# A change to a kernel

A Trainium2 kernel in Tile. Each change is traced through the code before it is run; then its result is given, and at the end why.

## The inputs

From the reference program:

~~~python
D_MODEL = 1024
BATCH = 1
SEQ = 128
DEPTH = 2
DEC_BATCH = 1
DEC_SEQ = 512
PAST_LEN = 256
GRID_W = 64
EPS = 1e-6
N_EVEN = (DEPTH + 1) // 2
N_ODD = DEPTH // 2
SSD_HEADS = 16
SSD_HEAD_DIM = 64
D_SSD = SSD_HEADS * SSD_HEAD_DIM
SSD_GROUPS = 2
SSD_STATE = 64
SSD_CONV_W = 4
SSD_CHUNK = 128
SSD_CONV_CH = D_SSD + 2 * SSD_GROUPS * SSD_STATE
ATT_HEADS = 8
ATT_HALF_DIM = 64
ATT_V_DIM = 2 * ATT_HALF_DIM
D_ATT = ATT_HEADS * ATT_V_DIM
Q_BLOCK = 128
ROPE_THETA = 10000.0
AXIS_ROT_DIM = ATT_HALF_DIM // 2
D_RNN = 1024
RNN_BLOCKS = 16
RNN_BLOCK_W = D_RNN // RNN_BLOCKS
RNN_CONV_W = 4
RG_C = 8.0
D_FF = 2816
FFN_CONV_W = 3
D_IN_EVEN = D_SSD + SSD_CONV_CH + 2 * SSD_HEADS + 3 * D_ATT
D_IN_ODD = 2 * D_RNN
kernel_name = 'hybrid_ssd_diffattn_rglru_dit_step'
~~~

The reference program's inputs, by name, type and shape:

~~~text
x_prompt: float32 [1, 128, 1024]
x_sample: float32 [1, 512, 1024]
c: float32 [1, 1024]
cache_attn_k: float32 [1, 1, 256, 8, 2, 64]
cache_attn_v: float32 [1, 1, 256, 8, 128]
state_ssd_fwd: float32 [1, 1, 16, 64, 64]
state_ssd_bwd: float32 [1, 1, 16, 64, 64]
state_lru_fwd: float32 [1, 1, 1024]
state_lru_bwd: float32 [1, 1, 1024]
c_ctx: float32 [1024]
w_mod: float32 [2, 1024, 6144]
b_mod: float32 [2, 6144]
norm_mix_g: float32 [2, 1024]
norm_ffn_g: float32 [2, 1024]
ssd_attn_w_in: float32 [1, 1024, 5408]
ssd_conv_w: float32 [1, 4, 1280]
ssd_conv_b: float32 [1, 1280]
ssd_a_log: float32 [1, 2, 16]
ssd_dt_bias: float32 [1, 2, 16]
ssd_d: float32 [1, 16]
ssd_norm_g: float32 [1, 1024]
diff_lambda: float32 [1, 4, 64]
diff_norm_g: float32 [1, 128]
ssd_attn_w_out: float32 [1, 2048, 1024]
lru_w_in: float32 [1, 1024, 2048]
lru_conv_w: float32 [1, 4, 1024]
lru_conv_b: float32 [1, 1024]
lru_wa: float32 [1, 2, 16, 64, 64]
lru_ba: float32 [1, 2, 1024]
lru_wx: float32 [1, 2, 16, 64, 64]
lru_bx: float32 [1, 2, 1024]
lru_lambda: float32 [1, 2, 1024]
lru_w_out: float32 [1, 1024, 1024]
ffn_w_up: float32 [2, 1024, 5632]
ffn_conv_w: float32 [2, 3, 5632]
ffn_conv_b: float32 [2, 5632]
ffn_w_down: float32 [2, 2816, 1024]
final_norm_g: float32 [1024]
~~~

## The kernel

This version passes the check below. Parts that the changes do not touch are left out, as marked.

~~~python
import heapq
import math
from contextlib import ExitStack
import concourse.bass as bass
import concourse.tile as tile
from concourse import mybir
from concourse._compat import with_exitstack
F32 = mybir.dt.float32
F32R = mybir.dt.float32r
AF = mybir.ActivationFunctionType
OP = mybir.AluOpType
AX = mybir.AxisListType.X
D = 1024
KD = D // 128
NP = 128
NS = 512
GAP = 4
S0 = NP + GAP
NT = S0 + NS
NT2 = NT // 2
HALF = 322
OFF = 512 - HALF
EPS = 1e-6
D_FF = 2816
NF = D_FF // 128
HEADS = 8
PAST = 256
SWAP16 = list(range(16, 32)) + list(range(16))
CHUNKS = [(0, NP)] + [(S0 + 128 * i, S0 + 128 * (i + 1)) for i in range(NS // 128)]
STREAMS = ((0, slice(0, NP)), (1, slice(S0, NT)))
# ... lines 31 to 45 stand in the diff
    pass
class Weights:
    def __init__(self, nc, pool, items):
        self.nc, self.pool, self.items = nc, pool, items
        self.loaded = self.freed = self.queued = self.next = 0
        self.raw, self.parts, self.pieces = {}, {}, []
        self.n_raw, self.n_part, self.n_sum = 3, 3, 4
        self.n_w = self.n_s = 0
        self.sums = self.over = None
        self.limit = len(items)
    def pump(self):
        while self.loaded < min(len(self.items), self.freed + self.n_raw, self.limit):
            ap, kt, w, _ = self.items[self.loaded]
# ... lines 59 to 62 left out
    def split(self, pool, src, tag, bufs, low):
        kt, w = src.shape[1:]
        n = 1024 if tag == "w" else NT
        hi, lo = (pool.tile([128, n], F32R, name=tag + p, tag=tag + p, bufs=bufs)[:, :kt * w].rearrange(
# ... lines 67 to 70 left out
    def block(self, i):
        raw = self.raw.pop(i)
        if self.items[i][3] == "held":
            hi, lo = (self.over.tile(list(raw.shape), F32R, name=f"{p}{i}") for p in ("hi", "lo"))
# ... lines 75 to 91 left out
    def ahead(self, n=100):
        self.pump()
        for _ in range(n):
# ... lines 95 to 119 left out
    def get(self):
        if self.next not in self.parts:
            self.ahead()
        p = self.parts.pop(self.next)
        self.next += 1
        return p
# ... lines 126 to 130 left out
    def done(self, w=1, s=0):
        self.n_w -= w
        self.n_s -= s
class Mods:
# ... lines 135 to 138 left out
        self.n_first, self.first = 0, None
# ... lines 140 to 157 left out
    def step(self):
        self.flush()
        if self.next < len(self.todo):
            self.todo[self.next][1](self.raw.pop(self.next))
            self.next += 1
            self.pump()
@with_exitstack
def tile_hybrid_step(ctx: ExitStack, tc: tile.TileContext, a, o):
# ... lines 166 to 170 left out
    const = ctx.enter_context(tc.tile_pool(name="const", bufs=1))
    keep = ctx.enter_context(tc.tile_pool(name="keep", bufs=1))
    wpool = ctx.enter_context(tc.tile_pool(name="weights", bufs=1))
    dpool = ctx.enter_context(tc.tile_pool(name="scratch", bufs=1, space=bass.MemoryType.DRAM))
    ident = const.tile([128, 128], F32, name="ident")
    tri = const.tile([128, 2, 128], F32, name="tri")
# ... lines 177 to 184 stand in the diff
    k.sq = keep.tile([128, NT], F32, name="sq")
    PAR = []
    def rows(name, ap, n):
        PAR.append((name, ap, n))
# ... lines 189 to 211 left out
    rows("g_fin", vec(a["final_norm_g"]), 8)
    total = sum(n for _, _, n in PAR)
    nblk = (total + 127) // 128
    PC = const.tile([128, nblk * 128], F32, name="PC")
    pcol = {}
    def par(name, i=0, n=1):
# ... lines 218 to 224 stand in the diff
        nc.scalar.copy(t[:, NP:S0], zeros[:, :GAP])
    modc = [const.tile([128, 2, 48], F32, name=f"modc{l}") for l in range(2)]
    acol = [[const.tile([128, 2, KD], F32, name=f"acol{l}{w}") for w in range(2)] for l in range(2)]
    scp = const.tile([128, KD, 32], F32, name="scp")
    acc_pool = ctx.enter_context(tc.tile_pool(name="acc", bufs=1))
    def fma(out, in0, scalar, in1, op0=OP.mult, op1=OP.add, **kw):
        nc.vector.scalar_tensor_tensor(out, in0, scalar, in1, op0=op0, op1=op1, **kw)
    def make_mod(l, part, kt, half=None):
# ... lines 233 to 253 left out
        def finish(acc):
# ... lines 255 to 263 left out
            if part in (1, 4):
                g = par(("g_mix" if part == 1 else "g_ffn") + str(l), 2 * j0, n)
                for s in range(2):
                    fma(acol[l][part // 4][:, s, 2 * j0:2 * j0 + n], modc[l][:, s, i0:i0 + n], 1.0, g,
                        op0=OP.add, op1=OP.mult)
        return run
# ... lines 270 to 275 stand in the diff
            for half in range(2) for part in (1, 0) for kt in range(KD)]
    n_first = len(todo)
    todo += [(map_rows(l, part, kt, 0, 1024), make_mod(l, part, kt))
             for l in range(2) for part in range(6) if l or part > 1 for kt in range(KD)]
    mctx = ExitStack()
    M = Mods(nc, mctx.enter_context(tc.tile_pool(name="maps", bufs=1, side="right")), todo)
    M.n_first = n_first
    w_in = a["ssd_attn_w_in"][0]
    w_out = a["ssd_attn_w_out"][0]
# ... lines 285 to 289 left out
    for what, t in plan:
        add_w(w_in, 0, 8, (1024 if what == "x" else 0) + 128 * t)
    for h in range(HEADS):
        for b in (2336, 3360, 4384):
# ... lines 294 to 300 stand in the diff
        up, dn = a["ffn_w_up"][l], a["ffn_w_down"][l]
        base = 0
        starts = []
        for n in FF_CHUNKS:
            starts.append(base)
            base += n
        def ups(c, j0, j1):
# ... lines 308 to 316 stand in the diff
                downs(c - 1)
            ups(c, early(c), n)
        downs(len(FF_CHUNKS) - 1, True)
# ... lines 320 to 330 stand in the diff
    def after(n, f):
        heapq.heappush(k.events, (k.clock + n, k.count, f))
        k.count += 1
    def tick(n=1):
        k.clock += n
        while k.events and k.events[0][0] <= k.clock:
            heapq.heappop(k.events)[2]()
        for e in list(k.bg):
            e[1] -= n
            while e[1] <= 0:
                try:
                    e[1] += next(e[0])
                except StopIteration:
                    k.bg.remove(e)
                    break
# ... lines 346 to 349 left out
    def until(cond):
        while not cond():
            assert k.bg or k.events
            tick(1)
    def drain(*es):
        until(lambda: not any(e in k.bg for e in es))
    def mm3(ps, w, x, c0, c1, p0, start, stop):
        (whi, wlo), (xhi, xlo) = w, x
        nc.tensor.matmul(ps[:whi.shape[-1], p0:p0 + c1 - c0], whi, xhi[:, c0:c1], start=start, stop=False)
        nc.tensor.matmul(ps[:whi.shape[-1], p0:p0 + c1 - c0], whi, xlo[:, c0:c1], start=False, stop=False)
        nc.tensor.matmul(ps[:whi.shape[-1], p0:p0 + c1 - c0], wlo, xhi[:, c0:c1], start=False, stop=stop)
    def wk(w, kt):
        return w[0][:, kt], w[1][:, kt]
    def wide():
        return k.psum.tile([128, 1024], F32, name="wide", tag=k.wide_tag, bufs=k.wide_bufs)
    def gemm(xs, n=1, n_k=None, tail=True):
        n_k = n_k or len(xs)
        W.ahead()
        ws, ps = [], []
        for _ in range(n):
            ws.append(W.get())
            ps.append(wide())
        for kt, x in enumerate(xs):
            for w, p in zip(ws, ps):
                for c0, c1 in HALVES:
                    mm3(p, wk(w, kt), x, c0, c1, OFF + c0, kt == 0, kt == n_k - 1)
                tick(2)
        W.limit = len(items)
        W.done(n)
        M.step()
# ... lines 380 to 416 stand in the diff
        nc.scalar.copy(hi[:, n0:n1], src)
        (lo_eng or nc.vector).tensor_sub(lo[:, n0:n1], src, hi[:, n0:n1].bitcast(F32))
    def conv(pool, ps, cw, cb, ntaps, t, nt, tag, bufs):
        out = pool.tile([128, NT], F32, name=tag, tag=tag, bufs=bufs)
        conv_into(out, ps, cw, cb, ntaps, t, nt)
        return out
    def conv_into(out, ps, cw, cb, ntaps, t, nt):
        left = ntaps // 2
        nc.scalar.activation(out, ps, AF.Identity, scale=par(cw, left * nt + t), bias=par(cb, t))
        for j in range(ntaps):
            s = j - left
            if s < 0:
                fma(out[:, -s:], ps[:, :NT + s], par(cw, j * nt + t), out[:, -s:])
# ... lines 430 to 455 stand in the diff
            k.m_tags.append(tag)
# ... lines 457 to 463 stand in the diff
            c0, c1 = CHUNKS[c]
            nc.tensor.matmul(m[:, 16 * i:16 * i + 16], k.sq[:, c0:c1], ones[:, :16], start=True, stop=True)
        v = acc_pool.tile([128, 5], F32, name="msq", tag="msq", bufs=2)[:, :n]
        nc.vector.tensor_scalar(v, m[:, 0:16 * n:16], 1.0 / D, EPS, op0=OP.mult, op1=OP.add)
# ... lines 468 to 507 stand in the diff
        k.m_tags = ["m", "o"]
        k.narrow = narrow
        k.wide_tag, k.wide_bufs = ("s", 2) if narrow else ("g", 3)
    sctx = ExitStack()
    def small_loads():
        pool = sctx.enter_context(tc.tile_pool(name="state", bufs=1, side="right"))
# ... lines 514 to 544 left out
    xd = dpool.tile([128, KD, NT], F32, name="xd")
    def start():
        with ExitStack() as st:
            pool = st.enter_context(tc.tile_pool(name="p0", bufs=1))
# ... lines 549 to 591 left out
            s2 = pool.tile([128, 16], F32, name="s2")
# ... lines 593 to 596 left out
            sums = pool.tile([128, 5], F32, name="sums")
            rs = pool.tile([128, 5], F32, name="rs")
# ... lines 599 to 622 left out
                t = pool.tile([128, NT], F32, name="xs", tag="xs", bufs=2)
# ... lines 624 to 629 left out
            def blocks():
# ... lines 631 to 649 left out
    def softplus(pool, out, x, sign, n):
        t = pool.tile([128, 4, n], F32, name="sp", tag="xw", bufs=1)
        ax, e, z, p = [t[:, i] for i in range(4)]
        nc.scalar.activation(ax, x, AF.Abs)
        nc.scalar.activation(e, ax, AF.Exp, scale=-1.0)
        nc.vector.tensor_scalar(ax, e, 2.0, None, op0=OP.add)
        nc.vector.reciprocal(z, ax)
        nc.vector.tensor_mul(z, z, e)
        nc.vector.tensor_mul(ax, z, z)
        nc.vector.tensor_scalar(p, ax, 1.0 / 15, None, op0=OP.mult)
        for c in (13, 11, 9, 7, 5, 3):
            fma(p, p, 1.0 / c, ax, op0=OP.add, op1=OP.mult)
# ... lines 662 to 671 stand in the diff
                tick(1)
            evac(ps[:, :c1 - c0], c0, c1)
        W.done()
        if maps:
            M.step()
        W.ahead()
# ... lines 678 to 680 left out
        for c, (c0, c1) in enumerate(CHUNKS):
            nc.tensor.transpose(g[:, 128 * c:128 * c + 128], src[:, c0:c1], ident)
        nc.scalar.copy(T[:, :, 128 * t:128 * t + 128], g[:, :640].rearrange("p (c f) -> p c f", c=5))
    def ssd(ctx2, ps):
# ... lines 685 to 809 left out
                mm = Ms[t] = pool.tile([128, 2, 640], F32, name="M", tag="M", bufs=2)
# ... lines 811 to 890 left out
        for what, t in plan:
# ... lines 892 to 908 left out
            if what == "x":
                late = t
        drain(*jobs)
        for d, nm in enumerate(("new_ssd_fwd", "new_ssd_bwd")):
            for g in range(2):
# ... lines 914 to 920 stand in the diff
        rope = pool.tile([128, 2, NS], F32, name="rope")
        nc.sync.dma_start(rope, a["k_rope"].rearrange("p (a t) -> p a t", a=2))
        nlam, subg = k.nlam, k.subg
        def rope_split(st, f, nm):
# ... lines 925 to 930 left out
            def split():
                hi = pool.tile([128, NS], F32R, name=nm + "hi", tag=nm + "hi", bufs=2)
                lo = pool.tile([128, NS], F32R, name=nm + "lo", tag=nm + "lo", bufs=2)
# ... lines 934 to 937 left out
        def project(h):
            st = Core()
            pk = pool.tile([128, 2, 128], F32, name="pk", tag="pk", bufs=2)
            st.pv = pool.tile([128, 2, 128], F32, name="pv", tag="pv", bufs=2)
            nc.gpsimd.dma_start(pk, a["cache_attn_k"][0, 0, :, h].rearrange("(i p) c d -> p i (c d)", p=128))
            nc.gpsimd.dma_start(st.pv, a["cache_attn_v"][0, 0, :, h].rearrange("(i p) e -> p i e", p=128))
            def keys(fp):
# ... lines 945 to 949 left out
                lo = pool.tile([128, PAST], F32R, name="pklo", tag="pklo", bufs=2)
# ... lines 951 to 955 left out
            for nm in "qk":
                f = pool.tile([128, NS], F32, name="f", tag="f", bufs=2)
                fp = pool.tile([128, NP], F32, name="fp" + nm, tag="fp" + nm, bufs=2)
                def out(p, c0, c1):
                    if c0 == 0:
                        nc.scalar.copy(fp, p[:, :NP])
                        nc.scalar.copy(f[:, :c1 - S0], p[:, S0:c1])
                    else:
                        nc.scalar.copy(f[:, c0 - S0:], p)
                half_unit(H, out, False)
                until(lambda: k.scored >= h - 1)
                rope_split(st, f, nm)
                setattr(st, nm + "p", fp)
                if nm == "k":
                    after(ATT[2], lambda: keys(fp))
# ... lines 971 to 976 stand in the diff
                st.v = pool.tile([128, 5, 128], F32, name="v", tag="v", bufs=2)
                m = mtile()
                for c in range(4):
                    nc.tensor.transpose(m[:, 128 * c:128 * c + 128], f[:, CHUNKS[c][0]:CHUNKS[c][1]], ident)
                nc.scalar.copy(st.v[:, :4], m.rearrange("p (c e) -> p c e", c=4))
# ... lines 982 to 994 left out
            r = pool.tile([128, 2], F32, name="rs", tag="rs", bufs=2)
# ... lines 996 to 1001 left out
        def scores(u, c):
            st, j = sts[u[0]], u[1]
# ... lines 1004 to 1044 left out
        def grab(src, n):
            w = 128 * n
            sq = pool.tile([128, 512], F32, name="osq", tag="sw", bufs=2)
# ... lines 1048 to 1066 left out
        def attend():
            us = [[h, j] for h in range(HEADS) for j in range(5)]
            todo = {}
            for i in range(len(us) + 4):
                short = i < len(us) and us[i][1] == 4
                if i < len(us):
# ... lines 1073 to 1079 stand in the diff
                if 2 <= i < len(us) + 2:
                    u = us[i - 2]
                    values(u)
                    if u[1] == 4:
                        k.valued = u[0] + 1
                    if u[1] >= 3:
# ... lines 1086 to 1163 stand in the diff
                nc.vector.tensor_sub(y[:, L], y[:, L], y[:, R])
            def part(kt):
                split_into((t24[0][kt], t24[1][kt]), full[kt + 4], lo_eng=nc.gpsimd if kt % 2 else nc.vector)
                if kt == 3:
                    W.done(0, 2)
            def last_parts():
                for kt in range(4):
                    split_into((hhi[kt], hlo[kt]), full[kt][:, L], NT2, NT)
                for kt in range(4):
                    split_into((t3[0][kt], t3[1][kt]), full[kt][:, R], 0, NT2)
                W.done(0, 2)
            def quarter(pair, i, c):
                return [(h[:, c], lo[:, c]) for h, lo in zip(pair[0][i:i + 4], pair[1][i:i + 4])]
# ... lines 1177 to 1179 left out
            def conv_steps(out, u, t, at, then):
                cw, cb = f"ffn_cw{l}", f"ffn_cb{l}"
# ... lines 1182 to 1187 left out
            def gated(j, c, v):
                def times():
                    nc.vector.tensor_mul(c, c, v)
                def split():
                    hid[j] = [pool.tile([128, NT], F32R, name=n, tag=n, bufs=N_HID) for n in ("hidh", "hidl")]
# ... lines 1193 to 1196 left out
            def up_out(j, gate, ps):
                c = tmp()
                conv_into(c, ps, f"ffn_cw{l}", f"ffn_cb{l}", 3, j + NF * gate, 2 * NF)
                if gate:
                    gated(j, c, vals.pop(j))
                else:
                    vals[j] = c
            def up_pair(j):
# ... lines 1205 to 1220 left out
                p1 = product(a11, B11)
# ... lines 1222 to 1245 left out
            def down(c):
                js = range(ffn_starts[c], ffn_starts[c] + FF_CHUNKS[c])
                until(lambda: all(j in hid for j in js))
                xs = [hid.pop(j) for j in js]
                for n in range(8):
# ... lines 1251 to 1279 stand in the diff
                    if j >= N_PLAIN:
                        up_pair(j)
            for kt in range(4):
# ... lines 1283 to 1293 stand in the diff
                if c:
# ... lines 1295 to 1305 stand in the diff
            psum_plan(st.enter_context(tc.tile_pool(name="psl", bufs=1, space=PSUM)), False)
            out_pool = st.enter_context(tc.tile_pool(name="lasts", bufs=1))
# ... lines 1308 to 1325 stand in the diff
            def gates_in(t):
                b = bd[t % 2]
                for i, nm in enumerate(("lru_wa", "lru_wx")):
                    for s in range(2):
                        r = slice(64 * s, 64 * s + 64)
                        nc.sync.dma_start(b[r, :, i, r], a[nm][0, :, 2 * t + s].rearrange("d k j -> k d j"))
            def tmp(tag, bufs=1):
                return pool.tile([128, NT], F32, name=tag, tag=tag, bufs=bufs)
            gys = {}
            def recur(t, ps):
                xr = conv(pool, ps, "lru_cw", "lru_cb", 4, t, 8, "xr", 3)
                v = Core()
                def parts():
# ... lines 1339 to 1341 left out
                def blocks():
# ... lines 1343 to 1381 left out
                def scan(d):
# ... lines 1383 to 1388 left out
                    nc.vector.tensor_tensor_scan(t1[:, ::-1], e[:, ::-1], t2[:, ::-1], par("h1", t),
                                                 op0=OP.mult, op1=OP.add)
                    nc.vector.tensor_copy(last[:, 1, t:t + 1], t1[:, 0:1])
                    nc.gpsimd.tensor_add(hs[0][0], hs[0][0], t1)
# ... lines 1393 to 1402 stand in the diff
                    at += 2 + LRU[3 + d]
                    after(at, lambda d=d: forms(d))
                after(at + LRU[5], roots)
                after(at + LRU[5] + LRU[6], lambda: scan(0))
                after(at + LRU[5] + LRU[6], lambda: scan(1))
                after(at + LRU[5] + LRU[6] + LRU[7], gated)
            def gelu(t, ps):
                g = gys[t] = tmp("gy", 8)
                nc.scalar.activation(g, ps, AF.Square)
                c = math.sqrt(2 / math.pi)
                nc.vector.tensor_scalar(g, g, c * 0.044715, c, op0=OP.mult, op1=OP.add)
                nc.vector.tensor_mul(g, g, ps)
                after(5, lambda: nc.scalar.activation(g, g, AF.Tanh))
# ... lines 1416 to 1442 stand in the diff
            nc.vector.tensor_copy(lt, m[:16, :128])
            for d, nm in enumerate(("new_lru_fwd", "new_lru_bwd")):
                nc.scalar.dma_start(o[nm][0, 0].rearrange("(t c) -> t c", c=128), lt[8 * d:8 * d + 8])
            k.n_sqt, k.sq_tag = 3, "sqt"
# ... lines 1447 to 1452 left out
    with ExitStack() as fin:
# ... lines 1454 to 1470 left out
        def final(n, hf):
            nonlocal yt
            if n == -1:
                yt = fin.enter_context(tc.tile_pool(name="fin", bufs=1, side="right")).tile([128, 5, D], F32, name="yt")
                return
            if wait:
                to_rows(*wait.pop(0))
            if n is not None:
                c0, c1 = PARTS[hf]
                xg = k.tmp.tile([128, NT], F32, name="xg", tag=k.sq_tag, bufs=k.n_sqt)
                nc.scalar.activation(xg[:, c0:c1], X[:, n, c0:c1], AF.Copy, scale=par("g_fin", n))
                wait.append((n, hf, xg))
                return
            after(NORM[0], lambda: after(NORM[1], lambda r=rstd_cols(PART_CHUNKS[hf]): outputs(hf, r)))
            if hf:
                until(lambda: not k.events)
        ffn(1, final)
_INS = ["x_prompt", "x_sample", "c", "cache_attn_k", "cache_attn_v", "state_ssd_fwd", "state_ssd_bwd",
# ... lines 1489 to 1499 left out
    const = np.concatenate([np.eye(128), i[:, None] <= i[None, :], i[:, None] >= i[None, :]], 1).astype(np.float32)
# ... lines 1501 to 1518 left out
    given = {n: _np.ascontiguousarray(inputs[n]) for n in _INS}
# ... lines 1520 to 1529 left out
~~~

## The check

Each version is built for the chip and then run in the instruction-level simulator with its race detector on. The run must end, and the outputs must be finite and agree with the reference within bounds. A version can fail by a data race, a semaphore race, a deadlock, NaN or inf, wrong values, a read of memory that it has not written, or a refusal by the build. The simulator fills memory that was never written with NaN and refuses most reads of bytes that still belong to an earlier tile. Tile gives a tile its slot at its first write; tiles of one tag take their slots in the order in which the code first writes them, while other ready work may be reordered; a deadlock over slots is found when the kernel is built.

## Change 1, to the kernel above

~~~diff
--- before.py
+++ after.py
@@ -31,15 +31,19 @@
 HALVES = ((0, HALF), (HALF, NT))
 CUT = S0 + 256
 PARTS = ((0, CUT), (CUT, NT))
+PART_OFF = 512 - CUT
 PART_CHUNKS = ((0, 1, 2), (3, 4))
 PART_SEGS = (((0, 0, NP), (1, S0, CUT)), ((1, CUT, NT),))
-NORM = (6, 5, 4, 1)
+NORM = (4, 3, 3, 2)
 FF_CHUNKS = (3, 3, 3, 3, 3, 3, 4)
 N_PLAIN = 2
 N_HID, N_FT = 4, 5
 SUMS = (18, 10, 5)
 FFN = (4, 3, 4, 3, 4, 4)
+STEP = 28
 LRU = (9, 9, 27, 3, 10, 7, 8, 6)
+GIVE = (1, 4)
+TAIL = (5, 0, 3, 3)
 ATT = (12, 6, 7, 3, 3, 5, 0, 3, 3)
 SSD = (25, 5, 9, 1, 4, 3, 3, 5, 3, 7, 4, 2, 1, 3)
 class Core:
@@ -177,8 +181,6 @@
     ones = const.tile([128, 128], F32, name="ones")
     zeros = const.tile([128, 32], F32, name="zeros")
     expo = const.tile([128, 8], F32, name="expo")
-    eps = const.tile([128, 1], F32, name="eps")
-    root = const.tile([128, 1], F32, name="root")
     X = keep.tile([128, KD, NT], F32, name="X")
     hhi = [keep.tile([128, NT], F32R, name=f"hhi{i}") for i in range(KD)]
     hlo = [keep.tile([128, NT], F32R, name=f"hlo{i}") for i in range(KD)]
@@ -218,7 +220,6 @@
         return PC[:, pcol[name] + i:pcol[name] + i + n]
     nc.vector.memset(ones, 1.0)
     nc.vector.memset(zeros, 0.0)
-    nc.vector.memset(eps, EPS)
     nc.gpsimd.memset(expo, -0.5)
     nc.vector.memset(X[:, :, NP:S0], 0.0)
     for t in hhi + hlo:
@@ -270,6 +271,8 @@
     items = []
     def add_w(ap, r0, kt, c0, w=128, kind=None):
         items.append((ap[r0:r0 + 128 * kt, c0:c0 + w], kt, w, kind))
+    def held(n):
+        return "held" if n > 2 else None
     def map_rows(l, part, kt, c0, w):
         return a["w_mod"][l, kt * 128:(kt + 1) * 128, part * 1024 + c0:part * 1024 + c0 + w]
     todo = [(map_rows(0, part, kt, 512 * half, 512), make_mod(0, part, kt, half))
@@ -294,7 +297,7 @@
             add_w(w_in, 0, 8, b + 128 * h)
     for half in range(2):
         for n in range(8):
-            add_w(w_out, 1024 * half, 8, 128 * n)
+            add_w(w_out, 1024 * half, 8, 128 * n, kind=held(n) if half else None)
     def early(c):
         return 1 if c else FF_CHUNKS[c]
     def ffn_items(l):
@@ -308,9 +311,9 @@
             for j in range(starts[c] + j0, starts[c] + j1):
                 add_w(up, 0, 8, 128 * j, kind="pair" if j >= N_PLAIN else None)
                 add_w(up, 0, 8, D_FF + 128 * j, kind="pair" if j >= N_PLAIN else None)
-        def downs(c, held=False):
+        def downs(c, last=False):
             for n in range(8):
-                add_w(dn, 128 * starts[c], FF_CHUNKS[c], 128 * n, kind="held" if held and n > 2 else None)
+                add_w(dn, 128 * starts[c], FF_CHUNKS[c], 128 * n, kind=held(n) if last else None)
         for c, n in enumerate(FF_CHUNKS):
             ups(c, 0, early(c))
             if c:
@@ -320,11 +323,11 @@
         return starts
     ffn_starts = ffn_items(0)
     lw_in, lw_out = a["lru_w_in"][0], a["lru_w_out"][0]
-    for t in range(8):
-        add_w(lw_in, 0, 8, 1024 + 128 * t)
-        add_w(lw_in, 0, 8, 128 * t)
+    lru_order = [("x", 0), ("x", 1), ("g", 0)] + [u for t in range(1, 7) for u in (("x", t + 1), ("g", t))] + [("g", 7)]
+    for what, t in lru_order:
+        add_w(lw_in, 0, 8, 128 * t + (1024 if what == "x" else 0))
     for n in range(8):
-        add_w(lw_out, 0, 8, 128 * n, kind="held" if n > 2 else None)
+        add_w(lw_out, 0, 8, 128 * n, kind=held(n))
     ffn_items(1)
     W = Weights(nc, wpool, items)
     k.bg, k.events, k.clock, k.count = [], [], 0, 0
@@ -380,37 +383,6 @@
         if tail:
             W.ahead()
         return [p[:, OFF:OFF + NT] for p in ps]
-    def in_parts(xs, evac, then=None, width=3):
-        ws = []
-        for hf in range(2 if then else 1):
-            free = []
-            n = 0
-            while n < 8:
-                ns = range(n, min(8, n + (width if n == 0 and hf == 0 else 1)))
-                W.ahead()
-                if hf == 0:
-                    ws += [W.get() for _ in ns]
-                ps = []
-                for _ in ns:
-                    if not then:
-                        ps.append(wide())
-                    else:
-                        if not free:
-                            t = wide()
-                            free = [t[:, :512], t[:, 512:]]
-                        ps.append(free.pop(0))
-                for kt, x in enumerate(xs):
-                    for i, p in zip(ns, ps):
-                        for c0, c1 in (PARTS[hf],) if then else HALVES:
-                            mm3(p, wk(ws[i], kt), x, c0, c1, 0 if then else OFF + c0, kt == 0, kt == len(xs) - 1)
-                            tick(1)
-                if hf or not then:
-                    W.done(sum(i < 3 for i in ns))
-                for i, p in zip(ns, ps):
-                    evac(i, hf, p if then else p[:, OFF:OFF + NT])
-                n += len(ns)
-            if then:
-                then(hf)
     H = list(zip(hhi, hlo))
     def split_into(pair, src, n0=0, n1=NT, lo_eng=None):
         hi, lo = pair
@@ -430,26 +402,13 @@
             elif s > 0:
                 fma(out[:, :NT - s], ps[:, s:], par(cw, j * nt + t), out[:, :NT - s])
     def square_acc(n, c0=0, c1=NT):
-        src = X[:, n, c0:c1]
+        sq = k.sq[:, c0:c1]
         if n == 0:
-            nc.scalar.activation(k.sq[:, c0:c1], src, AF.Square)
+            nc.scalar.activation(sq, X[:, n, c0:c1], AF.Square)
         else:
             t = k.tmp.tile([128, NT], F32, name="sqt", tag=k.sq_tag, bufs=k.n_sqt)[:, c0:c1]
-            nc.scalar.activation(t, src, AF.Square)
-            nc.vector.tensor_add(k.sq[:, c0:c1], k.sq[:, c0:c1], t)
-    def rms_rows():
-        ps = wide()
-        nc.scalar.activation(root, ones[:, :1], AF.Ln)
-        nc.scalar.activation(root, root, AF.Exp)
-        t = k.tmp.tile([128, NT], F32, name="sqt", tag=k.sq_tag, bufs=k.n_sqt)
-        for c0, c1 in HALVES:
-            nc.tensor.matmul(ps[:, OFF + c0:OFF + c1], ones, k.sq[:, c0:c1], start=True, stop=False)
-        nc.scalar.activation(t, X[:, 7], AF.Square)
-        for c0, c1 in HALVES:
-            p = ps[:, OFF + c0:OFF + c1]
-            nc.tensor.matmul(p, ones, t[:, c0:c1], start=False, stop=True)
-            nc.scalar.activation(k.sq[:, c0:c1], p, AF.Ln, scale=1.0 / D, bias=eps)
-            nc.scalar.activation(k.sq[:, c0:c1], k.sq[:, c0:c1], AF.Exp, scale=-0.5)
+            nc.scalar.activation(t, X[:, n, c0:c1], AF.Square)
+            nc.vector.tensor_add(sq, sq, t)
     def mtile(tag=None):
         if tag is None:
             tag = k.m_tags.pop(0)
@@ -457,7 +416,7 @@
         return k.psum.tile([128, 512], F32, name="mt", tag=tag, bufs=1)
     def small():
         return mtile("m" if k.narrow else None)
-    def rstd_cols(chunks=range(5)):
+    def rstd_cols(chunks):
         m = mtile()
         n = len(chunks)
         for i, c in enumerate(chunks):
@@ -468,40 +427,105 @@
         r = acc_pool.tile([128, 5], F32, name="rstd", tag="rstd", bufs=2)[:, :n]
         nc.gpsimd.tensor_tensor(r, v, expo[:, :n], op=OP.pow)
         return r
-    def normed(src, A, B):
-        ts = {}
+    def rstd_rows(r, hf):
+        m = mtile()
+        for i in range(len(PART_CHUNKS[hf])):
+            nc.tensor.matmul(m[:, 128 * i:128 * i + 128], r[:, i:i + 1].to_broadcast([128, 128]), ident,
+                             start=True, stop=True)
+        at = 0
+        for _, c0, c1 in PART_SEGS[hf]:
+            nc.scalar.copy(k.sq[:, c0:c1], m[:, at:at + c1 - c0])
+            at += c1 - c0
+    def norm_part(hf, l, which, keep=None, at=NORM):
+        box, ts = Core(), {}
+        k.fresh[hf] = False
+        segs = PART_SEGS[hf]
+        def cols():
+            box.r = rstd_cols(PART_CHUNKS[hf])
         def low(kt):
-            t = ts.pop(kt)
-            if kt % 2 or not B:
-                (nc.gpsimd if kt % 2 else nc.vector).tensor_sub(hlo[kt], t, hhi[kt].bitcast(F32))
+            t, h, lo = ts.pop(kt), hhi[kt], hlo[kt]
+            if kt % 2:
+                c = slice(*PARTS[hf])
+                nc.gpsimd.tensor_sub(lo[:, c], t[:, c], h[:, c].bitcast(F32))
                 return
-            for s, cols in STREAMS:
-                fma(hlo[kt][:, cols], t[:, cols], B(s, kt), hhi[kt][:, cols].bitcast(F32), op0=OP.add, op1=OP.subtract)
-        for kt in range(KD):
-            t = ts[kt] = k.tmp.tile([128, NT], F32, name="sqt", tag=k.sq_tag, bufs=k.n_sqt)
-            if kt % 2 or not B:
-                nc.gpsimd.memset(t[:, NP:S0], 0.0)
-            for s, cols in STREAMS:
-                fma(t[:, cols], k.sq[:, cols], A(s, kt), src[:, kt, cols], op0=OP.mult, op1=OP.mult)
-                if B and kt % 2:
-                    nc.scalar.activation(t[:, cols], t[:, cols], AF.Identity, bias=B(s, kt))
-                elif B:
-                    nc.scalar.activation(hhi[kt][:, cols], t[:, cols], AF.Identity, bias=B(s, kt))
-            if kt % 2 or not B:
-                nc.scalar.copy(hhi[kt], t)
+            for s, c0, c1 in segs:
+                B = modc[l][:, s, 24 * which + kt:24 * which + kt + 1]
+                fma(lo[:, c0:c1], t[:, c0:c1], B, h[:, c0:c1].bitcast(F32), op0=OP.add, op1=OP.subtract)
+        def gen(kt):
+            if kt < KD:
+                t = ts[kt] = keep[kt] if keep else k.tmp.tile([128, NT], F32, name="sqt", tag=k.sq_tag, bufs=k.n_sqt)
+                if hf == 0 and (kt % 2 or keep):
+                    nc.gpsimd.memset(t[:, NP:S0], 0.0)
+                for s, c0, c1 in segs:
+                    A, B = acol[l][which][:, s, kt:kt + 1], modc[l][:, s, 24 * which + kt:24 * which + kt + 1]
+                    fma(t[:, c0:c1], k.sq[:, c0:c1], A, X[:, kt, c0:c1], op0=OP.mult, op1=OP.mult)
+                    nc.scalar.activation((t if kt % 2 else hhi[kt])[:, c0:c1], t[:, c0:c1], AF.Identity, bias=B)
+                if kt % 2:
+                    c = slice(*PARTS[hf])
+                    nc.scalar.copy(hhi[kt][:, c], t[:, c])
             if kt:
                 low(kt - 1)
-        low(KD - 1)
-    def modulated(l, which):
-        normed(X, lambda s, kt: acol[l][which][:, s, kt:kt + 1],
-               lambda s, kt: modc[l][:, s, 24 * which + kt:24 * which + kt + 1])
+            k.fresh[hf] = kt == KD
+        after(at[0], cols)
+        after(at[0] + at[1], lambda: rstd_rows(box.r, hf))
+        for kt in range(KD + 1):
+            after(at[0] + at[1] + at[2] + at[3] * kt, lambda kt=kt: gen(kt))
+    k.fresh = [True, True]
     def add_part(p, hf, n, l, part):
         h0 = PARTS[hf][0]
         for s, c0, c1 in PART_SEGS[hf]:
             fma(X[:, n, c0:c1], p[:, c0 - h0:c1 - h0], modc[l][:, s, 8 * part + n:8 * part + n + 1], X[:, n, c0:c1])
-    def add_gated(ps, n, l, part):
-        for s, cols in STREAMS:
-            fma(X[:, n, cols], ps[:, cols], modc[l][:, s, 8 * part + n:8 * part + n + 1], X[:, n, cols])
+    def gemm_parts(n):
+        W.ahead()
+        ws, ps = [], []
+        for _ in range(n):
+            ws.append(W.get())
+            ps.append(wide())
+        for hf, (c0, c1) in enumerate(PARTS):
+            for w, p in zip(ws, ps):
+                until(lambda: k.fresh[hf])
+                for kt in range(KD):
+                    mm3(p, wk(w, kt), H[kt], c0, c1, PART_OFF + c0, kt == 0, kt == KD - 1)
+                    tick(1)
+        W.done(n)
+        W.ahead()
+        return [p[:, PART_OFF:PART_OFF + NT] for p in ps]
+    def out_parts(xs, evac, then, bank, first, ready):
+        ws = []
+        for hf, (c0, c1) in enumerate(PARTS):
+            n = 0
+            while n < 8:
+                ns = range(n, n + (1 if n or hf else first))
+                ps = {}
+                def products(i, k0, k1):
+                    for kt in range(k0, k1):
+                        mm3(ps[i], wk(ws[i], kt), xs[kt], c0, c1, 0, kt == 0, kt == len(xs) - 1)
+                        tick(1)
+                for i in ns:
+                    W.ahead()
+                    if hf == 0:
+                        ws.append(W.get())
+                    ps[i] = bank()
+                    products(i, 0, len(xs) - 1)
+                if n == 0 and hf == 0:
+                    ready()
+                for i in ns:
+                    products(i, len(xs) - 1, len(xs))
+                    if hf and i < 3:
+                        W.done()
+                    evac(i, hf, ps[i])
+                if hf == 0:
+                    M.step()
+                n = ns[-1] + 1
+            then(hf)
+    def half_banks():
+        free = []
+        def bank():
+            if not free:
+                t = wide()
+                free.extend((t[:, :512], t[:, 512:]))
+            return free.pop(0)
+        return bank
     k.n_sqt, k.sq_tag = 3, "sqt"
     def psum_plan(pool, narrow):
         k.psum = pool
@@ -662,10 +686,12 @@
         fma(p, p, 1.0, z, op0=OP.add, op1=OP.mult)
         nc.vector.tensor_scalar(e, x, float(sign), 0.0, op0=OP.mult, op1=OP.max)
         fma(out, p, 2.0, e, op0=OP.mult, op1=OP.add)
-    def half_unit(xs, evac, maps=True):
+    def half_unit(xs, evac, maps=True, ready=None, cuts=HALVES):
         W.ahead()
         w = W.get()
-        for c0, c1 in HALVES:
+        for c0, c1 in cuts:
+            if ready:
+                until(lambda: ready(c0))
             ps = k.psum.tile([128, 512], F32, name="gh", tag="g", bufs=2)
             for kt, x in enumerate(xs):
                 mm3(ps, wk(w, kt), x, c0, c1, 0, kt == 0, kt == len(xs) - 1)
@@ -914,7 +940,7 @@
                 nc.gpsimd.dma_start(o[nm][0, 0, 8 * g:8 * g + 8].rearrange("(j h) p n -> (h p) j n", j=4),
                                     ends[d][:, :, g])
         sctx.close()
-    def attention(ctx2, OT):
+    def attention(ctx2, octx, OT):
         pool = k.tmp = ctx2.enter_context(tc.tile_pool(name="att", bufs=1))
         k.n_sqt = 2
         k.m_tags = ["m"]
@@ -971,6 +997,8 @@
             f = pool.tile([128, NT], F32, name="vf", tag=k.sq_tag, bufs=k.n_sqt)
             def outv(p, c0, c1):
                 nc.scalar.copy(f[:, c0:c1], p)
+                if h == HEADS - 1:
+                    give(X, c0, c1, reload if c0 else None)
             half_unit(H, outv, False)
             until(lambda: k.valued >= h - 1)
             def tokens_v():
@@ -1073,7 +1101,7 @@
                     while len(sts) <= us[i][0]:
                         yield 1
                     scores(us[i], 0)
-                    yield 1 if short else ATT[5]
+                    yield 1 if short else k.pace[0]
                 if i in todo:
                     place(*todo.pop(i))
                 done = None
@@ -1086,78 +1114,122 @@
                         n = 4 if u[1] == 3 else 1
                         dst = OT[:, u[0], S0:] if n == 4 else OT[:, u[0], :NP]
                         done = grab(sts[u[0]].o[:, :128 * n], n)
-                    yield 1 if short else ATT[6]
+                    yield 1 if short else k.pace[1]
                 if i < len(us):
                     scores(us[i], 1)
                     if short:
                         k.scored = us[i][0] + 1
-                    yield 1 if short else ATT[7]
+                    yield 1 if short else k.pace[2]
                 if done:
                     normalize(*done, n)
                     todo[i + 1] = (done[0], n, dst)
                 if 1 <= i < len(us) + 1:
                     flip(us[i - 1])
-                    yield 1 if short else ATT[8]
-        for t in range(KD - 1):
-            after(5 * t + 8, lambda t=t: square_acc(t))
+                    yield 1 if short else k.pace[3]
+        def scale_y():
+            for t in range(KD):
+                after(5 * t + 8, lambda t=t: square_acc(t))
+            def rows(rs):
+                for hf in range(2):
+                    rstd_rows(rs[hf], hf)
+                for t in range(KD):
+                    after(5 * t + 5, lambda t=t: fma(X[:, t], X[:, t], par("ssd_g", t), k.sq, op0=OP.mult, op1=OP.mult))
+            after(5 * KD + 8, lambda: after(12, lambda rs=[rstd_cols(c) for c in PART_CHUNKS]: rows(rs)))
+        k.given = set()
+        def give(src, c0, c1, then=None, n=KD):
+            def one(kt):
+                split_into(H[kt], src[:, kt, c0:c1], c0, c1, nc.gpsimd if kt % 2 else nc.vector)
+                if then:
+                    after(GIVE[1], lambda: then(kt))
+                if kt == n - 1:
+                    k.given.add(c0)
+            k.given.discard(c0)
+            for kt in range(n):
+                after(GIVE[0] * kt, lambda kt=kt: one(kt))
+            tick(0)
+        def reload(kt):
+            nc.gpsimd.dma_start(X[:, kt], xd[:, kt])
+        scale_y()
+        k.pace = ATT[5:]
         e = spawn(attend())
         for h in range(HEADS):
             project(h)
-        until(lambda: not k.events)
-        rms_rows()
-        normed(X, lambda s, kt: par("ssd_g", kt), None)
-        nc.gpsimd.dma_start(X, xd)
-        def residual(n, last):
-            def out(p, c0, c1):
-                for s, cols in STREAMS:
-                    b0, b1 = max(c0, cols.start), min(c1, cols.stop)
-                    if b0 < b1:
-                        fma(X[:, n, b0:b1], p[:, b0 - c0:b1 - c0], modc[0][:, s, 16 + n:17 + n], X[:, n, b0:b1])
-            half_unit(H, out)
-            if last and n < 7:
-                square_acc(n)
-        for n in range(8):
-            residual(n, False)
-        drain(e)
-        for kt in range(KD):
+        k.pace = TAIL
+        def out(p, c0, c1):
             for s, cols in STREAMS:
-                split_into(H[kt], OT[:, kt, cols], cols.start, cols.stop)
-        for n in range(8):
-            residual(n, True)
-        rms_rows()
-        k.n_sqt = 3
+                b0, b1 = max(c0, cols.start), min(c1, cols.stop)
+                if b0 < b1:
+                    fma(X[:, k.n, b0:b1], p[:, b0 - c0:b1 - c0], modc[0][:, s, 16 + k.n:17 + k.n], X[:, k.n, b0:b1])
+            if k.n == 7:
+                give(OT, c0, c1, n=KD - 1)
+        for k.n in range(8):
+            if k.n == 7:
+                k.given.clear()
+            half_unit(H, out, ready=lambda c0: k.n or c0 in k.given, cuts=PARTS if k.n == 7 else HALVES)
+        def bank():
+            return k.psum.tile([128, 512], F32, name="gh", tag="g", bufs=2)
+        def ready():
+            drain(e)
+            until(lambda: not k.events)
+            ctx2.close()
+            for s, cols in STREAMS:
+                split_into(H[7], OT[:, 7, cols], cols.start, cols.stop)
+            octx.close()
+            k.m_tags = ["m", "o"]
+            open_sums(0)
+            hold(hctx, "held0")
+        def evac(n, hf, p):
+            add_part(p, hf, n, 0, 2)
+            square_acc(n, *PARTS[hf])
+        def then(hf):
+            if hf == 0:
+                norm_part(0, 0, 1, k.full)
+            else:
+                until(lambda: k.fresh[0])
+        until(lambda: len(k.given) == 2)
+        hctx = ExitStack()
+        out_parts(H, evac, then, bank, 2, ready)
+        W.over = None
+        hctx.close()
+    def open_sums(l):
+        k.sctx = ExitStack()
+        pool = W.sums = k.sctx.enter_context(tc.tile_pool(name=f"sums{l}", bufs=1, side="right"))
+        k.full = [None] * KD
+        for i, kt in enumerate((4, 6, 5, 7, 0, 2, 1, 3)):
+            k.full[kt] = pool.tile([128, NT], F32, name="full", tag="slo" if i % 2 else "shi", bufs=W.n_sum)
+        W.n_s = W.n_sum
+    def hold(ctx, name):
+        k.tmp = W.over = ctx.enter_context(tc.tile_pool(name=name, bufs=1, side="right"))
+        k.sq_tag, k.n_sqt = "sqx", 2
     with ExitStack() as ev:
         psum_plan(ev.enter_context(tc.tile_pool(name="ps1", bufs=1, space=PSUM)), True)
         ps = start()
         with ExitStack() as c2:
             ssd(c2, ps)
-        evp = ev.enter_context(tc.tile_pool(name="ev", bufs=1))
-        OT = evp.tile([128, KD, NT], F32, name="OT")
+        octx = ExitStack()
+        OT = octx.enter_context(tc.tile_pool(name="ev", bufs=1)).tile([128, KD, NT], F32, name="OT")
         with ExitStack() as c2:
-            attention(c2, OT)
+            attention(c2, octx, OT)
     def ffn(l, final=None):
         with ExitStack() as st:
             psum_plan(st.enter_context(tc.tile_pool(name=f"psf{l}", bufs=1, space=PSUM)), False)
             pool = k.tmp = st.enter_context(tc.tile_pool(name=f"ffn{l}", bufs=1))
-            sctx = ExitStack()
-            spool = W.sums = sctx.enter_context(tc.tile_pool(name=f"sums{l}", bufs=1))
+            spool = k.sctx.enter_context(tc.tile_pool(name=f"more{l}", bufs=1, side="right"))
             k.n_sqt, k.sq_tag = N_FT, "ft"
             L, R = slice(0, NT2), slice(NT2, NT)
-            full = [None] * KD
-            for i, kt in enumerate((4, 6, 5, 7, 0, 2, 1, 3)):
-                tag = "slo" if i % 2 else "shi"
-                full[kt] = spool.tile([128, NT], F32, name="full", tag=tag, bufs=W.n_sum)
-            W.n_s = W.n_sum
+            full = k.full
             t24 = [[spool.tile([128, NT], F32R, name=f"t24{p}{i}") for i in range(4)] for p in "hl"]
             t3 = [[spool.tile([128, NT2], F32R, name=f"t3{p}{i}") for i in range(4)] for p in "hl"]
-            modulated(l, 1)
+            norm_part(1, l, 1, full)
             hid, vals = {}, {}
             def tmp():
                 return pool.tile([128, NT], F32, name="ft", tag="ft", bufs=N_FT)
             def sums(kt):
                 x, y = full[kt], full[kt + 4]
-                for i, t in ((kt, x), (kt + 4, y)):
-                    nc.gpsimd.tensor_add(t, hhi[i].bitcast(F32), hlo[i].bitcast(F32))
+                if kt % 2 == 0:
+                    for i, t in ((kt, x), (kt + 4, y)):
+                        for s, cols in STREAMS:
+                            nc.vector.tensor_scalar(t[:, cols], t[:, cols], modc[l][:, s, 24 + i:25 + i], None, op0=OP.add)
                 nc.vector.tensor_sub(x[:, L], x[:, R], x[:, L])
                 nc.gpsimd.tensor_sub(x[:, R], y[:, R], x[:, R])
                 nc.vector.tensor_sub(y[:, R], y[:, R], x[:, L])
@@ -1251,29 +1323,30 @@
                     ps = gemm(xs, 1, tail=False)[0]
                     for s, cols in STREAMS:
                         fma(X[:, n, cols], ps[:, cols], modc[l][:, s, 40 + n:41 + n], X[:, n, cols])
-            def last_down(opool):
+            def last_down(hctx):
                 c = len(FF_CHUNKS) - 1
-                W.over = opool
-                js = range(ffn_starts[c], NF)
-                until(lambda: all(j in hid for j in js))
+                xs = []
+                for j in range(ffn_starts[c], NF):
+                    if j < NF - 1:
+                        until(lambda: j in hid)
+                        xs.append(hid.pop(j))
+                xs.append(None)
+                def ready():
+                    until(lambda: NF - 1 in hid)
+                    xs[-1] = hid.pop(NF - 1)
                 def evac(n, hf, p):
-                    if not final:
-                        add_gated(p, n, l, 5)
-                        if n < 7:
-                            square_acc(n)
-                        return
                     add_part(p, hf, n, l, 5)
                     square_acc(n, *PARTS[hf])
-                    final(n, hf)
+                    if final:
+                        final(n, hf)
                 def then(hf):
-                    until(lambda: not k.events)
-                    final(None, hf)
-                xs = [hid.pop(j) for j in js]
-                if final:
-                    in_parts(xs, evac, then, 6)
-                else:
-                    in_parts(xs, evac)
-                    rms_rows()
+                    if final:
+                        final(None, hf)
+                    elif hf == 0:
+                        norm_part(0, 1, 0)
+                    else:
+                        until(lambda: k.fresh[0])
+                out_parts(xs, evac, then, half_banks(), 6, ready)
                 W.over = None
             def ups(c, j0, j1):
                 for j in range(ffn_starts[c] + j0, ffn_starts[c] + j1):
@@ -1283,11 +1356,11 @@
                 after(SUMS[0] + SUMS[1] * kt, lambda kt=kt: sums(kt))
                 after(SUMS[0] + SUMS[1] * kt + SUMS[2], lambda kt=kt: part(kt))
             first = [(j, g) for j in range(N_PLAIN) for g in range(2)]
-            while first:
-                n = 2 if len(first) == 2 * N_PLAIN else 1
-                now, first = first[:n], first[n:]
-                for (j, g), ps in zip(now, gemm(H, n)):
-                    up_out(j, g, ps)
+            for (j, g), ps in zip(first, gemm_parts(3)):
+                up_out(j, g, ps)
+                M.step()
+            for j, g in first[3:]:
+                up_out(j, g, gemm(H)[0])
             last_parts()
             for c, n in enumerate(FF_CHUNKS):
                 ups(c, 0, early(c))
@@ -1295,11 +1368,13 @@
                     down(c - 1)
                 ups(c, early(c), n)
             W.sums = None
-            sctx.close()
-            with tc.tile_pool(name=f"over{l}", bufs=1) as opool:
-                if final:
-                    final(-1, 0)
-                last_down(opool)
+            k.sctx.close()
+            if final:
+                final(-1, 0)
+            with ExitStack() as hctx:
+                hold(hctx, f"over{l}")
+                k.sq_tag, k.n_sqt = "sqx", 3
+                last_down(hctx)
             k.n_sqt, k.sq_tag = 3, "sqt"
     def odd():
         with ExitStack() as st:
@@ -1308,18 +1383,19 @@
             lctx = ExitStack()
             pool = k.tmp = lctx.enter_context(tc.tile_pool(name="lru", bufs=1))
             k.n_sqt, k.sq_tag = 4, "t0"
-            modulated(1, 0)
+            norm_part(1, 1, 0)
             bd = [pool.tile([128, 2, 2, 128], F32, name=f"bd{i}") for i in range(2)]
             for b in bd:
                 nc.gpsimd.memset(b, 0.0)
             cols = pool.tile([128, 6, 2, 8], F32, name="lcols")
             cb = [cols[:, i].rearrange("p d t -> p (d t)") for i in range(6)]
             hba, hbx, s2, s4 = range(4)
-            nc.vector.tensor_scalar(cb[hba], par("lru_ba", 0, 16), 0.5, None, op0=OP.mult)
-            nc.vector.tensor_scalar(cb[hbx], par("lru_bx", 0, 16), 0.5, None, op0=OP.mult)
-            softplus(pool, cb[4], par("lru_lam", 0, 16), -1, 16)
-            nc.vector.tensor_scalar(cb[s2], cb[4], -2.0, None, op0=OP.mult)
-            nc.vector.tensor_scalar(cb[s4], cb[4], -4.0, None, op0=OP.mult)
+            def rates():
+                nc.vector.tensor_scalar(cb[hba], par("lru_ba", 0, 16), 0.5, None, op0=OP.mult)
+                nc.vector.tensor_scalar(cb[hbx], par("lru_bx", 0, 16), 0.5, None, op0=OP.mult)
+                softplus(pool, cb[4], par("lru_lam", 0, 16), -1, 16)
+                nc.vector.tensor_scalar(cb[s2], cb[4], -2.0, None, op0=OP.mult)
+                nc.vector.tensor_scalar(cb[s4], cb[4], -4.0, None, op0=OP.mult)
             last = out_pool.tile([128, 2, 8], F32, name="last")
             def col(i, d, t):
                 return cols[:, i, d, t:t + 1]
@@ -1393,10 +1469,12 @@
                 def gated():
                     fma(gys[t], hs[0][0], 0.5, gys[t], op0=OP.mult, op1=OP.mult)
                     k.scanned = t + 1
-                after(1, blocks)
-                after(LRU[0], parts)
+                k.start = max(k.clock, k.start + STEP)
+                at0 = k.start - k.clock
+                after(at0 + 1, blocks)
+                after(at0 + LRU[0], parts)
                 for d in range(2):
-                    at = LRU[0] + LRU[1 + d]
+                    at = at0 + LRU[0] + LRU[1 + d]
                     after(at, lambda d=d: product(d, 0))
                     after(at + 1, lambda d=d: product(d, 1))
                     after(at + 2, lambda d=d: decay(d))
@@ -1416,27 +1494,31 @@
                 after(7, lambda: fma(g, g, 1.0, ps, op0=OP.add, op1=OP.mult))
             gates_in(0)
             gates_in(1)
-            p0, p1 = gemm(H, 2)
-            recur(0, p0)
-            gelu(0, p1)
-            for t in range(1, 8):
-                recur(t, gemm(H, 1)[0])
-                gelu(t, gemm(H, 1)[0])
+            k.start = 0
+            now = gemm_parts(3)
+            rates()
+            for what, t in lru_order:
+                (recur if what == "x" else gelu)(t, now.pop(0) if now else gemm(H)[0])
             until(lambda: k.scanned > 6)
             for t in range(7):
                 split_into(H[t], gys[t])
             until(lambda: not k.events)
             split_into(H[7], gys[7])
             lctx.close()
-            k.n_sqt, k.sq_tag = 4, "sqt"
-            pool = k.tmp = W.over = st.enter_context(tc.tile_pool(name="lout", bufs=1))
+            open_sums(1)
+            hctx = ExitStack()
+            hold(hctx, "held1")
             def evac(n, hf, p):
-                add_gated(p, n, 1, 2)
-                if n < 7:
-                    square_acc(n)
-            in_parts(H, evac)
-            rms_rows()
+                add_part(p, hf, n, 1, 2)
+                square_acc(n, *PARTS[hf])
+            def then(hf):
+                if hf == 0:
+                    norm_part(0, 1, 1, k.full)
+                else:
+                    until(lambda: k.fresh[0])
+            out_parts(H, evac, then, half_banks(), 1, lambda: None)
             W.over = None
+            hctx.close()
             m = mtile()
             nc.tensor.transpose(m[:16, :128], last.rearrange("p d t -> p (d t)"), ident)
             lt = out_pool.tile([16, 128], F32, name="lt")
~~~

### Trace

Step 1. The diff, hunk by hunk.
- Constants: PART_OFF = 512 - 388 = 124, a new NORM, STEP, GIVE = (1, 4), TAIL.
- `eps`, `root` and their memset go. `held(n)` is factored out and marks the second half of w_out.
- The odd layer's weight order becomes `lru_order`.
- `in_parts`, `rms_rows`, `normed`, `modulated` and `add_gated` go. `rstd_rows`, `norm_part`, `gemm_parts`, `out_parts` and `half_banks` come, touching k.sq, hhi, hlo, m banks and wide banks.
- `half_unit` gains `ready` and `cuts`.
- Attention: `scale_y`, `give`, `reload`; the OT pool moves to `octx`; the last residual pass uses `out_parts`.
- `open_sums` and `hold` open right-side pools.
- FFN: `sums` works from k.full, `last_down` uses `out_parts`.
- Odd layer: `rates`, STEP pacing, `gemm_parts(3)`.

Step 2. Weight order. `lru_order` is x0, x1, g0, then x(t+1), g(t) for t = 1..6, then g7. That is 3 + 12 + 1 = 16 units, each kind exactly eight times. The consumer loops over the same list and takes `now.pop(0)` for the first three, then `gemm(H)[0]`. Matrices and products match.

Step 3. `rstd_rows`. The stationary operand is r[:, i] broadcast to [128, 128] and the moving operand is the fp32 identity, so out[m, n] = r[n]. For hf 0 the chunks 0, 1, 2 fill 384 columns of m. The copies take m[0:128] to sq[0:128] and m[128:384] to sq[132:388]. For hf 1, 256 columns go to sq[388:644]. All stay in one 512-column bank, with start and stop set on each matmul. The regions are disjoint and nothing accumulates, so a cleared written-bit harms nothing (the Trainium skill, PSUM page). The indexing is right.

Step 4. PSUM offsets in `gemm_parts`. Part 0 writes 124..512 and part 1 writes 512..768. Each fits one bank of the 1024-wide tile, 388 and 256 columns. The returned view 124:768 is 644 wide. No bank is crossed.

Step 5. `scale_y`. Squares are issued at clocks 8, 13, .., 43, so all eight are in k.sq by 48, when the default argument `rs=[rstd_cols(c) ...]` is evaluated in the outer lambda. The rows follow 12 ticks later. The fma over X[:, t] takes all 644 columns. The gap of k.sq is the square of X's gap, which is likely 0 by then, so the product is a finite zero. Can the squares omit y's last tile? No, `range(KD)` covers it where `rms_rows` used to add it.

Step 6. `give(X, ...)` at head 7's value projection. The first half evacuates, then H[kt][0:322] is rewritten one kt per tick, while the second half reads only columns 322..644. Those are disjoint columns. The second give reloads X[:, kt] at 4 ticks after its split. Residual n = 0 evacuates its first half after 8 matmul ticks, so `reload(0)` precedes the fma in code order. Here X's gap columns are zeros, so H's gap remains 0. Nothing goes wrong at this use.

Step 7. The second use of `give`. When k.n is 7, cuts is PARTS, and `out` calls `give(OT, c0, c1, n=KD - 1)` with (0, 388) and later (388, 644). For kt = 0, `one` runs `split_into(H[kt], src[:, kt, c0:c1], c0, c1, ...)`, that is a read of OT[:, 0, 0:388].

First question: are heads 0..6 in OT by then? A head in `attend` takes 4 * (5+0+3+3) + 4 = 48 ticks. After the last projection the wait `k.valued >= h - 1` gives heads 0..5 valued. Seven residual units of 16 ticks plus 8 make 120 ticks, enough for head 6 and its placing on the following trips. That part closes by count, with tens of ticks spare.

Second question: which columns of OT are written? The destinations are `OT[:, u[0], S0:] if n == 4 else OT[:, u[0], :NP]`, so 132..644 and 0..128. Columns 128..132 are in neither. The allocation `OT = octx.enter_context(...).tile([128, KD, NT], F32, name="OT")` has no memset beside it, and no printed line writes OT's gap. The body of `place` is left out; its destination argument is one of those two slices.

Step 8. What the old code did there. It ran `for s, cols in STREAMS: split_into(H[kt], OT[:, kt, cols], cols.start, cols.stop)`, touching only written columns. The new code does the same for head 7: `split_into(H[7], OT[:, 7, cols], cols.start, cols.stop)`. Only the seven heads passing through `give` read 0:388 in one run. Hence `nc.scalar.copy(hi[:, n0:n1], src)` reads four columns of OT that nothing filled, for each kt in 0..6, on every schedule.

Step 9. What those bytes are. OT is allocated after the `ssd` ExitStack and its left-side pools close, so its space is likely that of earlier tiles. The read is either of another tile's bytes, which the simulator refuses, or of NaN fill.

Does anything hide it downstream? `add_part` uses PART_SEGS and skips the gap. But `norm_part` for even kt writes hhi only through `for s, c0, c1 in segs`, and the even branch of `low` is also segment-wise. The zero gap set once at start is not restored in hhi[0], [2], [4], [6]. The FFN products then have a bad gap, which the 3-tap `conv_into` carries into columns 127 and 132. So even a tolerated read would damage the result.

Step 10. `norm_part` with keep. The memset of t[:, NP:S0] is issued for hf 0 for every kept tile, so k.full's gap is 0 before `sums` uses it. Odd kt copies t over 0..388 including the gap, which is zeroed by the same memset. `sums` adds the bias only for even kt, as odd tiles had it added in place. The kt and kt + 4 parities agree.

Step 11. `out_parts` in attention. `bank()` gives two "g" banks and first = 2, so both are open while `ready()` drains `e`. The last kt needs H[7], split inside `ready` after `drain(e)`. `ctx2.close()` precedes `octx.close()`, which keeps the stack order, and OT's last readers are before its close. In the later parts `W.done()` runs for i < 3 in hf 1, which matches the three unheld weights. Totals of space cannot be formed, as many pool lines are left out.

Step 12. Weighing. The read of OT[:, 0..6, 128:132] is certain in the printed lines and comes in the first layer, before the new FFN and recurrence paths. It is expected to show as a read of bytes never written for this tile. NaN on the way is the next likeliest label. The residual doubt is that a left-out line fills that gap.

Verdict before the run: it reads memory that it has not written, or goes out of bounds (chance of passing: 10 in 100).

### Result

The version read memory that it had not written, or went out of bounds.

~~~text
RuntimeError: Attempt to read data for sbuf tensor OT_2809 (id: 308) accessed memory that's potentially conflicting with
  - E_2403 (line 798, id: 276)
~~~

## Trying a fix

Steps 7 to 9 found it: OT_2809 (id 308) is read in columns 128 to 132 by the new give(OT, ...), over bytes of E_2403 (line 798, id 276). Those columns need a first write; zeroing them at allocation also keeps H's gap zero. No other printed read repeats the slip.

~~~diff
--- before.py
+++ after.py
@@ -1209,4 +1209,5 @@
         octx = ExitStack()
         OT = octx.enter_context(tc.tile_pool(name="ev", bufs=1)).tile([128, KD, NT], F32, name="OT")
+        nc.vector.memset(OT[:, :, NP:S0], 0.0)
         with ExitStack() as c2:
             attention(c2, octx, OT)
~~~

The memset takes OT's bytes after the earlier tiles' last uses and gives columns 128 to 132 zeros, which the split carries into both halves of H. It adds no tile and no space. The remaining risk lies in what the stopped run hid: the closing order of right-side pools, space beside the held blocks, and waits on part banks, which rest partly on left-out lines. Chance of passing: 80 in 100.

The patched version gave wrong values.

~~~text
output 0 (1, 128, 1024): relative error 5.462e-06 (under 2e-2 is asked for); farthest at (0, 97, 585): -1.924822449684143 for -1.9246869087219238
output 1 (1, 512, 1024): relative error 6.651e-01 (under 2e-2 is asked for); farthest at (0, 265, 809): -15.94690990447998 for 9.8624906539917
output 2 (1, 1, 128, 8, 2, 64): relative error 6.839e-07 (under 2e-2 is asked for); farthest at (0, 0, 105, 7, 1, 25): 2.6893508434295654 for 2.6893579959869385
output 3 (1, 1, 128, 8, 128): relative error 6.852e-07 (under 2e-2 is asked for); farthest at (0, 0, 40, 0, 17): 3.370025634765625 for 3.37001895904541
output 4 (1, 1, 16, 64, 64): relative error 3.676e-06 (under 2e-2 is asked for); farthest at (0, 0, 14, 18, 60): 0.31107544898986816 for 0.311080664396286
[cut]
~~~

### A second try, on top of the first

The refused read is gone; a fault it hid shows. Output 0 is right; output 1 is farthest at token 265, column 397, inside part 1. (The message is cut after output 4.) In `ffn`, `norm_part(1, l, 1, full)` runs `gen(kt)` at 4 + 3 + 3 + 2 * kt, so `gen(4)` comes at 18 and `low(4)` inside `gen(5)` at 20. `sums(0)` comes at SUMS[0] = 18, queued later, so between them. It adds the bias to `full[4]` and subtracts in it; `low(4)` then builds `hlo[4]` columns 388 to 644 from that tile. The change set this off: kept tiles are now the sums' own operands, while SUMS stayed. `sums(0)` has to follow `low(4)`. Moving SUMS[0] to 21 supplies that and keeps NORM; the later pairs already follow.

~~~diff
--- before.py
+++ after.py
@@ -39,5 +39,5 @@
 N_PLAIN = 2
 N_HID, N_FT = 4, 5
-SUMS = (18, 10, 5)
+SUMS = (21, 10, 5)
 FFN = (4, 3, 4, 3, 4, 4)
 STEP = 28
~~~

With 21, `low(4)` at 20 reads `full[4]` before `sums(0)` rewrites it, and `low(5)` to `low(7)` end at 26, before `sums(1)` at 31. The last `part` moves to 56, while `last_parts` follows `gemm_parts(3)` and a `gemm`, about 66 ticks in. Both layers share the constant. No tile or space is added. The remaining risk is another wrong value in the cut outputs, or a left-out line that counts on the old time. Chance of passing: 88 in 100.

The patched version passed the check.

The run confirms both fixes together. The memset also ran alone, in the first try, where the refused read was gone and the values were wrong; the new time was not run alone. The patched version was not run on a chip. The patch cures both faults: OT's gap gets its own zeros, and `sums(0)` at 21 follows `low(4)` at 20. Nothing of the change is given up, but all `sums` and `part` events come 3 ticks later, and the order still rests on constants. Queuing them when `gen(KD)` ends would tie it to the last `low`.

## Why change 1 failed

The rule that decides the first fault comes from the stated check: the simulator refuses most reads of bytes that still belong to an earlier tile. The passing kernel split OT stream by stream (`for s, cols in STREAMS`), so it never touched the gap.

A chip would be harmed (not run), by the code. Stale values enter H's gap; for even kt `norm_part` writes hhi and hlo only over PART_SEGS, so they remain. The first FFN units multiply them, and the 3-tap `conv_into` carries them into real columns 127 and 132.

The second fault has another rule. Tile keeps the order in which the code issues its conflicting accesses to a tile, so an in-place update issued before the last reader of the old value is ordered faithfully and gives wrong numbers without a race. Before the change, `modulated(l, 1)` issued every `low` before any `sums` event was queued, and `sums` rebuilt its operands from hhi and hlo.

The trace in hindsight. The forecast for the change was right. Steps 7 to 9 decided it and hold. The result settles step 9's choice (refusal because of another tile's bytes) and the doubt that a left-out line fills the gap. Step 5 rests on left-out ssd lines for X's gap.

Step 10 checked the gap and the parity of the kept tiles, but not the due times of `low(4)` and `sums(0)`. The first try passed over this too, and its run gave wrong values in output 1; the patched version, which moves SUMS[0] past `low(4)`, passed.

To carry over. When per-segment reads of a tile are merged into one range across a gap, check that some line writes the gap of that source tile. When in-place work is queued by clock beside other events on the same tile, compute both due times.
